# A change to a kernel

A Trainium2 kernel in Tile. Each change is traced through the code before it is run; then its result is given, and at the end why.

## The inputs

From the reference program:

~~~python
D_MODEL = 1024
BATCH = 1
SEQ = 256
DEPTH = 1
DEC_BATCH = 1
DEC_SEQ = 1024
PAST_LEN = 128
HEAD_DIM = 64
A_HEADS = 8
A_KV_HEADS = 2
A_WINDOW = 128
B_GROUPS = ((128, 1), (512, 4), (2048, 16))
B_HEADS_PER_GROUP = 4
B_HEADS = B_HEADS_PER_GROUP * len(B_GROUPS)
N_BIAS_HEADS = A_HEADS + B_HEADS
REL_BUCKETS = 32
REL_MAX_DISTANCE = 1024
D_FF = 4 * D_MODEL
A_Q = A_HEADS * HEAD_DIM
A_KV = A_KV_HEADS * HEAD_DIM
B_W = B_HEADS * HEAD_DIM
B_OUT = B_HEADS_PER_GROUP * HEAD_DIM
IN_COLS = A_Q + 2 * A_KV + 3 * B_W + 2 * D_MODEL
RMS_EPS = 1e-6
NEG_INF = -1e30
kernel_name = 'hybrid_gated_window_dilated_encoder'
_drawn_inputs = setup_inputs
def setup_inputs(seed: int = 0) -> dict:
    key = jax.random.key(seed)
    ks = jax.random.split(key, 14)
    def nrm(k, shape, scale):
        return scale * jax.random.normal(k, shape, jnp.float32)
    return {
        'x_prompt': nrm(ks[0], (BATCH, SEQ, D_MODEL), 1.0),
        'x_sample': nrm(ks[1], (DEC_BATCH, DEC_SEQ, D_MODEL), 1.0),
        'rel_bias': nrm(ks[2], (REL_BUCKETS, N_BIAS_HEADS), 0.5),
        'g_mix': 1.0 + nrm(ks[3], (DEPTH, D_MODEL), 0.05),
        'w_in': nrm(ks[4], (DEPTH, D_MODEL, IN_COLS), D_MODEL ** -0.5),
        'b_gate': nrm(ks[5], (DEPTH, 2 * D_MODEL), 0.1),
        'w_branch_a': nrm(ks[6], (DEPTH, A_Q, D_MODEL), A_Q ** -0.5),
        'w_branch_b': nrm(ks[7], (DEPTH, B_OUT, D_MODEL), B_OUT ** -0.5),
        'w_out': nrm(ks[8], (DEPTH, D_MODEL, D_MODEL), D_MODEL ** -0.5),
        'attn_sink': nrm(ks[9], (DEPTH, A_HEADS), 0.5),
        'g_mlp': 1.0 + nrm(ks[10], (DEPTH, D_MODEL), 0.05),
        'w_up': nrm(ks[11], (DEPTH, D_MODEL, D_FF), D_MODEL ** -0.5),
        'w_down': nrm(ks[12], (DEPTH, D_FF, D_MODEL), D_FF ** -0.5),
        'g_final': 1.0 + nrm(ks[13], (D_MODEL,), 0.05),
    }
def setup_inputs(seed=0):
    import zlib
    import numpy as np
    out = dict(_drawn_inputs(seed))
    spreads = {}
    factors = {'g_mix': 6.058, 'b_gate': 8.0, 'attn_sink': 8.0, 'g_mlp': 4.64}
    for name, (base, spread) in spreads.items():
        noise = np.random.default_rng([zlib.crc32(name.encode()), seed]).standard_normal(out[name].shape)
        drawn = base * np.exp(spread * noise) if base else spread * noise
        out[name] = __import__('jax').numpy.asarray(drawn.astype(out[name].dtype))
    for name, factor in factors.items():
        out[name] = (out[name] * factor).astype(out[name].dtype)
    return out
~~~

## The kernel

This version passes the check below. Parts that the changes do not touch are left out, as marked.

~~~python
from contextlib import ExitStack
import numpy as np
import concourse.bass as bass
import concourse.tile as tile
from concourse import mybir
from concourse._compat import with_exitstack
from concourse.masks import make_identity
F32 = mybir.dt.float32
F32R = mybir.dt.float32r
AF = mybir.ActivationFunctionType
ALU = mybir.AluOpType
P = 128
D = 1024
KC = D // P
# ... lines 15 to 27 left out
N_M, N_Q, N_W, N_Z = 33, 8, 10, 3
# ... lines 29 to 41 left out
def _constants():
# ... lines 43 to 45 left out
    for step, window, same, _, _, length, zero in LINES:
# ... lines 47 to 52 left out
        hots.append((np.arange(BUCKETS + 1)[:, None] == b).astype(np.float32))
    return np.concatenate(hots, axis=1)
def _bands(start, length):
    tiles = []
    for i in range(length // P - 1):
        a = start + P * i
        tiles.append(([(0, P, a + 64, a)], 2 * P, 0))
    e = start + length
    tiles.append(([(0, 64, start, start), (64, 64, e - 64, e - P)], P, 64))
    return tiles
# ... lines 63 to 77 left out
):
# ... lines 79 to 92 left out
    small = ctx.enter_context(tc.tile_pool(name="small", bufs=4))
    slots = ctx.enter_context(tc.tile_pool(name="slots", bufs=N_M))
    psum = ctx.enter_context(tc.tile_pool(name="psum", bufs=1, space=PSUM))
    narrow, narrows = ExitStack(), []
    def slot(name, shape=(P, D), dt=F32):
        return slots.tile(list(shape), dt, name=name, tag="m", bufs=N_M)
    def wslot(name, shape=(P, D), dt=F32):
        return slots.tile(list(shape), dt, name=name, tag="w", bufs=N_W)
    def qslot(name, shape, dt=F32):
        return narrows[0].tile(list(shape), dt, name=name, tag="q", bufs=N_Q)
    def bank(tag, name=None):
        return psum.tile([P, 512], F32, name=name or tag, tag=tag, bufs={"mm": 3, "sc": 2, "pt": 2, "pv": 1}[tag])
# ... lines 105 to 129 left out
        def at(self, k, t0, n, nk=1):
# ... lines 131 to 140 left out
    def mm3(ps, pairs):
        seq = [x for (lh, ll), (rh, rl) in pairs for x in ((ll, rh), (lh, rl), (lh, rh))]
        for i, (a, b) in enumerate(seq):
# ... lines 144 to 146 left out
    def run(gen):
        for _ in gen:
            pass
    specs, ready = [], []
    def spec_cols(src, c):
        specs.append((src[:, :, c : c + P], (P, KC, P), wslot))
    for c in PLAIN:
        spec_cols(w_in3, OFF_G + P * c)
    for c in range(0, KC, 4):
        specs.append((w_b3[:, :, P * c : P * c + 4 * P], (P, 2, 4 * P), wslot))
    for c in range(0, KC, 2):
        specs.append((w_a3[:, :, P * c : P * c + 2 * P], (P, 4, 2 * P), wslot))
    n_out = len(specs)
    for h in range(2):
        for i in range(4):
            specs.append((w_out3[:, 2 * i : 2 * i + 2, 512 * h : 512 * h + 512], (P, 2, 512), wslot))
    specs[n_out + 2] = specs[n_out + 2][:2] + (slot,)
    taken, raws = [0], []
    def fetch():
        src, shape, _ = specs[len(raws)]
        raws.append(wslot("raw", shape))
        nc.sync.dma_start(raws[-1], src)
    def prepare_steps():
        i = len(ready)
        while len(raws) <= i:
            fetch()
        _, shape, make = specs[i]
        hi, lo = make("whi", shape, F32R), make("wlo", shape, F32R)
        ready.append((hi, lo))
        nc.scalar.activation(hi, raws[i], AF.Copy)
        yield
        nc.vector.tensor_tensor(lo, raws[i], hi.bitcast(F32), op=ALU.subtract)
    def prepare():
        for _ in prepare_steps():
            pass
    def weight(ahead=None):
        i = taken[0]
        taken[0] += 1
        while len(ready) < min(len(specs), i + 1 + (AHEAD if ahead is None else ahead)):
            prepare()
        while len(raws) < min(len(PLAIN), len(ready) + 1):
            fetch()
        return ready[i]
    ident = const.tile([P, P], F32, name="ident")
    make_identity(nc, ident)
    eps = const.tile([P, 1], F32, name="eps")
    nc.vector.memset(eps, EPS)
    bg = const.tile([P, 2 * KC], F32, name="bg")
    nsink = const.tile([P, AH], F32, name="nsink")
    tab = const.tile([P, P], F32, name="tab")
    nc.gpsimd.memset(tab, 0.0)
    nm_a = const.tile([P, AH, NT], F32, name="nm_a")
    l_a = const.tile([P, AH, NT], F32, name="l_a")
    flip = [0]
    def copy(out, in_, scale=None):
        flip[0] ^= 1
        if flip[0]:
            nc.scalar.activation(out, in_, AF.Copy, scale=1.0 if scale is None else scale)
        elif scale is None:
            nc.vector.tensor_copy(out, in_)
        else:
            nc.vector.tensor_scalar(out, in_, scale, None, op0=ALU.mult)
    NH = AH + 3 * BH
    scr_b = [dram.tile([T, 2, ROW], F32, name=f"scr_b{g}_") for g in range(3)]
    scr_o = [dram.tile([P, AH * HD], F32, name=f"scr_o{t}") for t in range(NT)]
    scr_x = [dram.tile([P, D], F32, name=f"scr_x{t}") for t in range(NT)]
    scr_u = [dram.tile([P, 7, 4, TH], F32, name=f"scr_u{g}") for g in range(FF // P // 8)]
    lines = {}
    def toeplitz(i, cols, first, lo):
        a = lines[i][:, :, :]
        n, length, zero = LINES[i][4:]
        return bass.AP(a.tensor, a.offset + length * lo + zero + first, [[n * length - 1, P], [length, 2], [1, cols]])
    def line(i, make):
        h0, n, length, _ = LINES[i][3:]
        first = sum(x[5] for x in LINES[:i])
        hs = make("z")[:, :length]
        nc.gpsimd.memset(hs, 0.0)
# ... lines 224 to 230 stand in the diff
        d = dram.tile([n, length], F32, name=f"line{i}")
        nc.gpsimd.dma_start(d, ln[h0 : h0 + n, :])
        wide = dram.tile([P, n, length], F32, name=f"wide{i}")
        nc.gpsimd.dma_start(wide, d[:, :].unsqueeze(0).to_broadcast([P, n, length]))
        lines[i] = wide
        yield
    act = [[None, None] for _ in range(7)]
    hp, xn = {}, {}
    def split_steps(hi, lo, src):
        nc.scalar.activation(hi, src, AF.Copy)
        yield
        nc.vector.tensor_tensor(lo, src, hi.bitcast(F32), op=ALU.subtract)
        yield
    def halves(which, raw):
        for i in range(2):
            act[which][i] = slot("chi", (P, 2, 512), F32R), slot("clo", (P, 2, 512), F32R)
            yield from split_steps(*act[which][i], raw[i])
    def steps_of(gen, n):
        for _ in range(n):
            next(gen, None)
    def left(which, k):
        hi, lo = act[which][k // 2]
        return hi[:, k % 2, :], lo[:, k % 2, :]
    def turned(t, tags=("pt", "pt")):
        banks = []
        for h in range(2):
            ps = bank(tags[h], "tr")
            for i in range(4):
                k = 4 * h + i
                nc.tensor.transpose(ps[:, P * i : P * (i + 1)], xn[t][:, P * k : P * (k + 1)], ident)
            banks.append(ps.rearrange("p (i q) -> p i q", i=4))
        del xn[t]
        return banks
    def six(ps, lefts, rights, first, last, mid=None):
        seq = [x for (lh, ll), (rh, rl) in zip(lefts, rights) for x in ((rl, lh), (rh, ll), (rh, lh))]
        for i, (a, b) in enumerate(seq):
            nc.tensor.matmul(ps, a, b, start=first and i == 0, stop=last and i == len(seq) - 1,
                             skip_group_check=True)
            if mid and i == len(seq) // 2 - 1:
                mid()
    def each(part, sub):
        hi, lo = part
        if sub is None:
            return [(hi[:, k, :], lo[:, k, :]) for k in range(KC)]
        if len(hi.shape) == 4:
            return [(hi[:, sub, k, :], lo[:, sub, k, :]) for k in range(4)]
        return [(hi[:, 4 * sub + k, :], lo[:, 4 * sub + k, :]) for k in range(4)]
    def seven(ps, which, right, sub, first=True, last=True, mid=None):
        six(ps, [left(which, k) for k in range(4)], each(right, sub), first, last, mid)
    def prompt(part, tag="pv", mid=None):
        ps = bank(tag)
        lefts = [(hp[k // 4][0][:, k % 4, :], hp[k // 4][1][:, k % 4, :]) for k in range(KC)]
        six(ps[:, :NP], lefts, each(part, None), True, True, mid)
        return ps
    def right_pair(cols, out, make=wslot, halt=False):
        eng = nc.vector if halt else nc.gpsimd
        raw = [make("raw", (P, KC, P)) for _ in range(2)]
        for i in range(2):
            nc.sync.dma_start(raw[i], cols[i])
        yield
        b11, b21, b12, b22 = raw[0][:, :4], raw[0][:, 4:], raw[1][:, :4], raw[1][:, 4:]
        ta, tb = make("ta", (P, 2, 4, P)), make("tb", (P, 2, 4, P))
        eng.tensor_tensor(tb[:, 0], b12, b11, op=ALU.subtract)
        eng.tensor_tensor(ta[:, 1], b22, b12, op=ALU.subtract)
        if halt:
# ... lines 296 to 299 left out
        for src, shape in ((raw[0], (P, KC, P)), (ta, (P, 2, 4, P)), (tb, (P, 2, 4, P)), (raw[1], (P, KC, P))):
            out.append((wslot("whi", shape, F32R), wslot("wlo", shape, F32R)))
# ... lines 302 to 313 left out
    def load_unit(u):
        st = {}
# ... lines 316 to 325 left out
        st["q"] = [Pair(slot("q", (P, NS), F32R), None) for _ in range(2)]
        for h in range(2):
            for a in range(2):
                nc.sync.dma_start(st["q"][h].s[HALVES[a], :].bitcast(F32), scr_qa[u][a, h, :, :NS])
        if u:
            load_prompt(u, st)
# ... lines 332 to 335 left out
        st["k"], st["v"] = shared["k"], shared["v"]
        return st
    def load_prompt(u, st):
        for h in range(2):
            st["q"][h].p = qslot("qp", (P, NP), F32R)
            for a in range(2):
                nc.sync.dma_start(st["q"][h].p[HALVES[a], :].bitcast(F32), scr_qa[u][a, h, :, NS:])
# ... lines 343 to 346 left out
        b = make("bias", (P, 2, 3 * P))
        nc.gpsimd.dma_start(b, toeplitz(0, 3 * P, -P, 2 * u))
        return b
    def load_bias_b(g, i, t, make):
        b = make("bias", (P, 2, 2 * P), n=2)
        if g == 2:
            nc.gpsimd.dma_start(b[:, :, :P], toeplitz(4, P, 0, 2 * i))
            nc.gpsimd.dma_start(b[:, :, P:], toeplitz(5, P, 0, 2 * i))
            return b, b[:, :, :P], b[:, :, P:]
        if t == 0:
            nc.gpsimd.dma_start(b, toeplitz(g + 1, 2 * P, -64, 2 * i))
            return b, None, None
        flat = b[:, :, :P]
        nc.gpsimd.dma_start(flat, toeplitz(3, P, 0, 2 * i))
        return None, flat, flat
    def values_rows(g, i, kt):
        c = (0, 256, 512 + P)[g] + P * i
        if kt >= 8:
            rows = scr_v[NS:, c : c + P]
            return rows[P * (kt - 8) : P * (kt - 7), :] if g == 0 else rows[kt - 8 :: 2, :]
        rows = scr_v[:NS, c : c + P]
        if g == 0:
            return rows[P * kt : P * kt + P, :]
        return rows[kt // 2 :: 4, :][P * (kt % 2) : P * (kt % 2) + P, :] if g == 1 else rows[kt::8, :]
    def batches():
        out = []
        for g in (2, 1, 0):
            for i in range(2):
                tiles = list(enumerate(_group_tiles(g)))
                while tiles:
                    n = 2 if len(tiles) > 1 and all(len(x[0]) == 1 and x[1] == P for _, x in tiles[:2]) else 1
                    out.append((g, i, tiles[:n]))
                    tiles = tiles[n:]
        return out
    BATCHES = batches()
    def attention_b(make):
        steps = [BATCHES[j : j + 2] for j in range(0, len(BATCHES), 2)]
        n = len(steps)
        held, rows, live, bias = {}, {}, {}, {}
        def load(j):
            if j >= n:
                return
            qk = held[j] = make("qk", (P, 2, 4 * P))
            for b, (g, i, tiles) in enumerate(steps[j]):
                o = 0
                for t, (pieces, W, _) in tiles:
                    for a, (p0, m, qa, ka) in enumerate(pieces):
                        nc.sync.dma_start(qk[:, b, o + p0 : o + p0 + m], scr_qb[g][i][:, qa : qa + m])
                        k = o + P + P * a
                        nc.sync.dma_start(qk[:, b, k : k + W], scr_kb[g][i][:, ka : ka + W])
                    o += 2 * P
                    if t == 0 or (g, t) == (1, 8):
                        bias[j, b] = load_bias_b(g, i, t, make)
        def load_v(j):
            if not 0 <= j < n:
                return
            v = rows[j] = make("v", (P, 2, 2, P))
            for b, (g, i, tiles) in enumerate(steps[j]):
                o = 0
                for t, (pieces, W, _) in tiles:
                    for _, _, _, ka in pieces:
                        for k in range(W // P):
                            nc.sync.dma_start(v[:, b, o, :], values_rows(g, i, ka // P + k))
                            o += 1
        def scores(j):
# ... lines 412 to 423 stand in the diff
                        ps, d = banks[h], HALVES[h]
                        for a, (p0, nq, _, _) in enumerate(pieces):
                            q, k = 2 * P * x + p0, 2 * P * x + P + P * a
# ... lines 427 to 444 stand in the diff
            for b, (_, _, tiles) in enumerate(steps[j]):
                ps = bank("pt")
                a = 2 * sum(W // P for _, (_, W, _) in tiles)
                for k in range(a):
                    nc.tensor.transpose(ps[:, P * k : P * k + P],
                                        s[:, b, k % 2, P * (k // 2) : P * (k // 2) + P], ident)
                out.append((ps, a))
# ... lines 452 to 460 stand in the diff
            for b, (g, i, tiles) in enumerate(steps[j]):
                for x, (t, (pieces, W, _)) in enumerate(tiles):
                    for h in range(2):
                        c = P * (2 * b + x) + HD * h
                        for k in range(W // P):
                            for a, r in enumerate(HALVES):
                                nc.tensor.matmul(pv[r, c : c + HD], pt[:, b, 2 * (x + k) + h, r],
                                                 v[:, b, x + a * (len(pieces) - 1) + k, HALVES[h]],
                                                 start=k == 0, stop=k == W // P - 1)
            return pv, st
        def leave(j, pv, st):
            o = make("o", (P, 4, ROW), n=2)
            for b, (g, i, tiles) in enumerate(steps[j]):
                c, nt = 2 * b, len(tiles)
                if b == 0 or nt != len(steps[j][0][2]) or nt == 1:
                    m = 4 if b == 0 and nt == len(steps[j][1][2]) == 2 else nt
                    copy(o[:, c : c + m, : 2 * HD], pv[:, P * c : P * (c + m)].rearrange("p (x c) -> p x c", c=P))
                    nc.gpsimd.tensor_copy(o[:, c : c + m, 2 * HD :], st[:, c : c + m, :])
                for x, (t, (pieces, _, _)) in enumerate(tiles):
                    for p0, nq, qa, _ in pieces:
                        nc.gpsimd.dma_start(scr_b[g][qa : qa + nq, i, :], o[p0 : p0 + nq, c + x, :])
        load(0)
        yield
        for j in range(n + 2):
# ... lines 485 to 503 stand in the diff
        yield
        yield
        unit0 = load_unit(0), load_bias(0, wslot)
        yield
        for i in range(2):
            h21[i] = slot("hhi", (P, 2, 512), F32R), slot("hlo", (P, 2, 512), F32R)
            for j in range(2):
                nc.sync.dma_start(h21[i][j].bitcast(F32), scr_h[i][:, j])
        prepare()
        yield
    unit0 = None
    first_part = ExitStack()
    first_part.enter_context(tc.manual_schedule(engines=ALL))
    h21 = [None, None]
    def home(t, k):
        return (act[A11], act[A12], h21, act[A22])[2 * (t // 4) + k // 4][k % 4 // 2]
    def h_at(k, t0, n):
        if t0 >= NS:
            (hi, lo), c, q = hp[k // 4], k % 4, slice(t0 - NS, t0 - NS + n)
        else:
            (hi, lo), c, q = home(t0 // P, k), k % 2, slice(t0 % 512, t0 % 512 + n)
        return hi[:, c, q], lo[:, c, q]
    with ExitStack() as pre:
        late = pre.enter_context(tc.tile_pool(name="values", bufs=1))
        def own(name, shape, dt=F32, n=1):
            return late.tile(list(shape), dt, name=name, tag=name, bufs=n)
        xs, sds = {}, {}
        gm = slot("gm")
        NV = (512, 384)
        v_raw, v_parts = {}, {}
        def load_x(t):
            xs[t] = slot("xt")
            nc.sync.dma_start(xs[t], x_rows(t))
        def load_v(v, i):
            raw = v_raw[v, i] = slot("vraw", (P, 2, NV[v]))
            ks = slice(2 * i, 2 * i + 2)
            if v == 0:
                nc.sync.dma_start(raw, w_in3[:, ks, OFF_V : OFF_V + 512])
            else:
                nc.sync.dma_start(raw[:, :, :P], w_in3[:, ks, 640 : 640 + P])
                nc.sync.dma_start(raw[:, :, P:], w_in3[:, ks, OFF_V + 512 : OFF_V + 768])
        def split_v(v, i):
            if v == 0:
                hi, lo = wslot("vhi", (P, 2, 512), F32R), wslot("vlo", (P, 2, 512), F32R)
            else:
                hi, lo = own("v2", (P, 2, 384), F32R, 8), own("v2", (P, 2, 384), F32R, 8)
            split(hi, lo, v_raw.pop((v, i)))
            v_parts[v, i] = hi, lo
        def square(t):
            xn[t] = slot("xn")
            ss = small.tile([P, 1], F32, name="ss")
            nc.scalar.activation(xn[t], xs[t], AF.Square, accum_out=ss)
            sds[t] = small.tile([P, 1], F32, name="sd")
            nc.scalar.activation(sds[t], ss, AF.Sqrt, bias=eps, scale=1.0 / D)
        def scale(t):
            rs = small.tile([P, 1], F32, name="rs")
            nc.vector.reciprocal(rs, sds.pop(t))
            nc.vector.scalar_tensor_tensor(xn[t], xs.pop(t), rs, gm, op0=ALU.mult, op1=ALU.mult)
        def two(name):
            return [slot(name, (P, 2, 512)) for _ in range(2)]
        def turn(t):
            if t in (0, 4):
                for x in (act[A11], act[A12]) if t == 0 else (h21, act[A22]):
                    for i in range(2):
                        x[i] = slot("hhi", (P, 2, 512), F32R), slot("hlo", (P, 2, 512), F32R)
# ... lines 569 to 571 left out
            banks = turned(t, ("pt", "sc"))
            yield
            jobs = []
            for h in range(2):
                if t >= 8:
                    cols = slice(P * (t - 8), P * (t - 7))
                    jobs.append((hp[h], cols, banks[h]))
                    continue
                cols = slice(P * (t % 4), P * (t % 4) + P)
                for i in range(2):
                    jobs.append((home(t, 4 * h + 2 * i), cols, banks[h][:, 2 * i : 2 * i + 2, :]))
            for (hi, _), cols, src in jobs:
                nc.scalar.activation(hi[:, :, cols], src, AF.Copy)
            for (hi, lo), cols, src in jobs:
# ... lines 586 to 593 left out
            for i in range(2):
                p0, p1 = (banks[h][:, 2 * i : 2 * i + 2, :] for h in range(2))
# ... lines 596 to 604 left out
        def values(t, v, ps, ks=range(KC)):
            n = NV[v]
            for k in ks:
                lh, ll = h_at(k, P * t, P)
                rh, rl = (x[:, k % 2, :] for x in v_parts[v, k // 2])
                for j, (a, b) in enumerate(((lh, rh), (lh, rl), (ll, rh))):
# ... lines 611 to 622 left out
        load_v(0, 0)
        load_v(0, 1)
        load_x(2)
        load_v(0, 2)
        load_v(0, 3)
# ... lines 628 to 632 left out
        load_v(1, 0)
        load_v(1, 1)
        load_x(6)
        load_x(7)
        load_v(1, 2)
        load_v(1, 3)
        load_x(8)
        load_x(9)
        warm = small.tile([P, 1], F32, name="sd")
# ... lines 642 to 658 left out
        pss = [bank("mm", "v") for _ in range(2)]
# ... lines 660 to 671 left out
        nc.vector.tensor_scalar(nsink, nsink, -1.0, None, op0=ALU.mult)
# ... lines 673 to 676 left out
        for t in range(2, NT):
# ... lines 678 to 690 left out
            ps = bank("mm", "v")
# ... lines 692 to 702 left out
        side = more()
# ... lines 704 to 706 left out
        for t in (4, 5, 6, 7, 8, 9, 0, 1, 2, 3):
            ps = bank("mm", "v")
            values(t, 1, ps)
            steps_of(side, 3)
            evac(t, 1, ps)
        run(side)
    if True:
        both = first_part.enter_context(tc.tile_pool(name="both", bufs=1))
        ticks, stores = [0], []
# ... lines 716 to 718 left out
        def store(dst, src):
            stores.append((ticks[0], dst, src))
        def flush(all_=False):
            while stores and (all_ or stores[0][0] < ticks[0]):
                nc.sync.dma_start(*stores.pop(0)[1:])
        class Rows:
# ... lines 725 to 733 left out
            def sum(self, t0, n, ps, other):
                out, a, b = self.views(t0, n, ps, other)
                nc.vector.scalar_tensor_tensor(out, a, self.scale, b, op0=ALU.mult, op1=ALU.add)
# ... lines 737 to 739 left out
        class Parts:
# ... lines 741 to 747 left out
            def sum(self, t0, n, ps, other):
                nc.vector.scalar_tensor_tensor(other, ps, self.scale, other, op0=ALU.mult, op1=ALU.add)
                split(*self.pieces(t0, n), other)
            def direct(self, t0, n, ps):
                hi, lo = self.pieces(t0, n)
                nc.scalar.activation(hi, ps[:, :n], AF.Copy, scale=self.scale)
                nc.vector.scalar_tensor_tensor(
                    lo, ps[:, :n], self.scale, hi.bitcast(F32), op0=ALU.mult, op1=ALU.subtract)
# ... lines 756 to 758 left out
                self.c = c
            def sum(self, t0, n, ps, other):
                z = stage("z")
                nc.vector.tensor_tensor(z, ps, other, op=ALU.add)
                store(scr_g[self.c][:, t0 : t0 + n], z)
            def direct(self, t0, n, ps):
                z = stage("z")[:, :n]
                nc.scalar.activation(z, ps[:, :n], AF.Copy)
                store(scr_g[self.c][:, t0 : t0 + n], z)
        def out_of(c):
            if c < 512:
                return Parts(scr_qa[c // P], 0.125)
            if c == 512:
                return Parts(scr_ka, 1.0)
            if c >= OFF_G:
                return Gate((c - OFF_G) // P)
            queries = c < OFF_K
            g, i = divmod((c - (OFF_Q if queries else OFF_K)) // P, 2)
            return Rows((scr_qb if queries else scr_kb)[g][i], g, 0.125 if queries else 1.0)
        def pair(b, parts, cols, nxt, hooks, beside):
            one, two = (out_of(c) for c in cols)
            x, y = bank("mm", "x"), bank("mm", "y")
            np_ = []
            nb = right_pair([w_in3[:, :, c : c + P] for c in nxt], np_, halt=True) if nxt else iter(())
            seven(x, A11, parts[0], 0, last=False, mid=beside)
            c1 = stage("c")
            nc.scalar.activation(c1, x, AF.Copy, scale=one.scale)
            steps_of(b, 2)
            beside()
            seven(y, A12, parts[0], 1, mid=beside)
            one.sum(0, 512, y, c1)
            steps_of(b, 2)
            beside()
            pa = prompt(parts[0], "mm", beside)
            next(nb, None)
            next(hooks, None)
            one.direct(NS, NP, pa)
            beside()
            seven(x, S2, parts[1], 0, False, False, beside)
            c2 = stage("c")
            nc.scalar.activation(c2, x, AF.Copy, scale=one.scale)
            steps_of(b, 2)
            beside()
            z = bank("mm", "z")
            seven(z, S3, parts[1], 1, last=False, mid=beside)
            c7 = stage("c")
            nc.scalar.activation(c7, z, AF.Copy, scale=two.scale)
            beside()
            next(hooks, None)
            def halfway():
                beside()
                steps_of(nb, 1)
            seven(x, S1, parts[2], 0, False, False, halfway)
            two.sum(512, 512, x, c7)
            steps_of(nb, 1)
            beside()
            next(hooks, None)
            seven(z, A22, parts[2], 1, False, mid=beside)
            one.sum(512, 512, z, c2)
            steps_of(nb, 2)
            beside()
            next(hooks, None)
            seven(x, S4, parts[3], 1, False, mid=beside)
            two.direct(0, 512, x)
            beside()
# ... lines 824 to 835 stand in the diff
        for j in range(len(PAIRS)):
            if j == len(PAIRS) - 1:
                hooks = entering()
            else:
                hooks = line((4, 5, 2, 3, 1, 0)[j], stage) if j < len(LINES) else iter(())
            b, p = pair(b, p, PAIRS[j], PAIRS[j + 1] if j + 1 < len(PAIRS) else None, hooks, tick)
        run(att_b)
        flush(True)
    first_part.close()
    narrows.append(narrow.enter_context(tc.tile_pool(name="narrows", bufs=N_Q)))
    merged = {}
    if True:
        att_pool = ExitStack()
        att = att_pool.enter_context(tc.tile_pool(name="att", bufs=3))
        def a3(name, shape=(P, 2, 3 * P), n=3, dt=F32):
            return att.tile(list(shape), dt, name=name, tag=name, bufs=n)
        tiles = []
        for t in range(NT):
            s0, m = (0, 8) if t < 8 else (8, 2)
            lo, hi = max(t - 1, s0), min(t + 1, s0 + m - 1)
            tiles.append((lo, P * (hi - lo + 1), P * (lo - t + 1)))
        live, units = {}, {}
        def scores(u, t):
            st, bias = units[u]
            lo, W, c0 = tiles[t]
            s = a3("s")
            m = small.tile([P, 2], F32, name="m", tag="m")
            nm, l = nm_a[:, 2 * u : 2 * u + 2, t], l_a[:, 2 * u : 2 * u + 2, t]
            for h in range(2):
                ps = bank("sc")
                q = st["q"][h][:, P * t : P * t + P]
                nc.tensor.matmul(ps[:, :W], q, st["k"][1][:, P * lo : P * lo + W], start=True, stop=False)
                nc.tensor.matmul(ps[:, :W], q, st["k"][0][:, P * lo : P * lo + W], start=False, stop=True)
                nc.vector.tensor_tensor_reduce(
                    s[:, h, :W], ps[:, :W], bias[:, h, c0 : c0 + W], 1.0, -3.0e38,
                    op0=ALU.add, op1=ALU.max, accum_out=m[:, h : h + 1],
                )
            nc.vector.scalar_tensor_tensor(nm, m, -1.0, nsink[:, 2 * u : 2 * u + 2], op0=ALU.mult, op1=ALU.min)
            for h in range(2):
                nc.scalar.activation(
                    s[:, h, :W], s[:, h, :W], AF.Exp, bias=nm[:, h : h + 1], accum_out=l[:, h : h + 1]
                )
            live[u, t] = s
        def transposes(u, t):
            W = tiles[t][1]
            s = live[u, t]
            pt = a3("pt", (P, 6, P), 2)
            jobs = [(b, h) for b in range(W // P) for h in range(2)]
            banks = []
            for i, (b, h) in enumerate(jobs):
                if i % 4 == 0:
                    banks.append((i, min(len(jobs), i + 4), bank("pt")))
                ps = banks[-1][2]
                nc.tensor.transpose(ps[:, P * (i % 4) : P * (i % 4) + P], s[:, h, P * b : P * b + P], ident)
            for i, e, ps in banks:
                copy(pt[:, i:e, :], ps[:, : P * (e - i)].rearrange("p (i q) -> p i q", q=P))
            live[u, t] = pt
        def values_of(u, t):
            lo, W, _ = tiles[t]
            pt = live.pop((u, t))
            v, rest = units[u][0]["v"]
            pv = bank("pv")
            for h in range(2):
                for b in range(W // P):
                    k = lo + b
                    src = v[:, k, HALVES[u // 2]] if k < 8 else rest[:, k - 8, HALVES[u // 2]]
                    for rows_ in HALVES:
                        nc.tensor.matmul(pv[rows_, HD * h : HD * h + HD], pt[:, 2 * b + h, rows_], src,
                                         start=b == 0, stop=b == W // P - 1)
            o = a3("o", (P, P), 4)
            copy(o, pv[:, :P])
# ... lines 907 to 913 left out
        def logits():
            for c in PLAIN:
                hi, lo = weight()
                for t0, n in BLOCKS[::2] + BLOCKS[1:2]:
                    ps = bank("mm")
# ... lines 919 to 940 left out
        def merge(i, t):
            r = rows_b.pop((i, t))
            nm, ls = r[:, :, :, 2 * HD : 2 * HD + 2], r[:, :, :, 2 * HD + 2 :]
            mm = small.tile([P, 2, 2], F32, name="mm_", tag="m")
            nc.vector.tensor_tensor(mm, nm[:, :, 0], nm[:, :, 1], op=ALU.min)
            nc.vector.tensor_tensor(mm, mm, nm[:, :, 2], op=ALU.min)
            e = small.tile([P, 2, 3, 2], F32, name="e", tag="e", bufs=2)
            nc.vector.tensor_tensor(e, mm.unsqueeze(2).to_broadcast([P, 2, 3, 2]), nm, op=ALU.subtract)
            nc.scalar.activation(e, e, AF.Exp)
            z = small.tile([P, 2, 3, 2], F32, name="z", tag="z", bufs=2)
            nc.vector.tensor_tensor(z, e, ls, op=ALU.mult)
# ... lines 952 to 954 left out
            nc.vector.tensor_tensor(e, e, z[:, :, 0].unsqueeze(2).to_broadcast([P, 2, 3, 2]), op=ALU.mult)
            yield
            for j in range(2):
                o = r[:, j, :, : 2 * HD].rearrange("p g (h d) -> p g h d", h=2)
                nc.vector.tensor_tensor(o, o, e[:, j].unsqueeze(3).to_broadcast([P, 3, 2, HD]), op=ALU.mult)
# ... lines 960 to 966 left out
        def merges_of(seq):
            load_rows(*seq[0])
            for n, x in enumerate(seq):
# ... lines 970 to 975 left out
    if True:
# ... lines 977 to 979 left out
        def turn_merged(t, tag="sc"):
# ... lines 981 to 983 left out
            ps = bank(tag)
# ... lines 985 to 987 left out
            parts = []
            for j in range(2):
                hi, lo = (x.at(j, P * t, P).rearrange("p (q m) -> p q m", m=k) for x in (ob_hi, ob_lo))
                parts.append((hi, lo, ps[:, P * j : P * j + P].rearrange("p (m q) -> p q m", m=k)))
            banks_t["b", t] = parts
            for hi, _, src in parts:
                nc.scalar.activation(hi, src, AF.Copy)
        def low_b(t):
            for hi, lo, src in banks_t.pop(("b", t)):
# ... lines 997 to 1001 left out
        def divide(t):
            o = rows_o[t]
            nc.vector.tensor_tensor(o, o, l_a[:, :, t].unsqueeze(2).to_broadcast([P, AH, HD]), op=ALU.mult)
        def turn_a(t):
# ... lines 1006 to 1008 left out
            o = rows_o.pop(t)
            ps = bank("pt")
# ... lines 1011 to 1015 left out
            parts = [(o_hi.at(k, P * t, P, per), o_lo.at(k, P * t, P, per), p3[:, k : k + per, :])
                     for k in range(0, 4, per)]
            banks_t["a", t] = parts
            for hi, _, src in parts:
                nc.scalar.activation(hi, src, AF.Copy)
        def low_a(t):
            for hi, lo, src in banks_t.pop(("a", t)):
# ... lines 1023 to 1070 left out
        run(merges)
# ... lines 1072 to 1074 left out
        jobs = [(x, b, c) for b in range(3) for x in "ba" for c in range(KC if x == "b" else 4)]
        jobs += [("a", b, c) for b in range(3) for c in range(4, KC)]
        sgs = {}
        def load_gate(i):
            if i < len(jobs):
                x, b, c = jobs[i]
# ... lines 1081 to 1086 left out
        def open_gate(i):
            if i < len(jobs):
                c = jobs[i][2] + KC * (jobs[i][0] == "b")
# ... lines 1090 to 1111 left out
        run(fill)
        load_gate(4)
        load_gate(5)
        side = {0: [(turn_a, 0)], 1: [(low_a, 0), (turn_a, 1)], 2: [(low_a, 1), (turn_merged, 4)],
# ... lines 1116 to 1122 left out
        for i, (x, b, c) in enumerate(jobs):
# ... lines 1124 to 1129 left out
            for f, t in side.get(i, ()):
# ... lines 1131 to 1141 left out
            ps = bank("mm")
            run(mm3(ps[:, :n], [((hi[:, k, cols], lo[:, k, cols]), tuple(y.at(k, t0, n) for y in src))
# ... lines 1144 to 1146 left out
            m, sg = mT.at(c, t0, n), sgs.pop(i)
            if x == "b":
                nc.vector.tensor_tensor(m, ps[:, :n], sg, op=ALU.mult)
            else:
                nc.vector.tensor_tensor(sg, ps[:, :n], sg, op=ALU.mult)
# ... lines 1152 to 1158 left out
    def turn_prompt(t, tags=("pt", "pt")):
# ... lines 1160 to 1163 left out
        banks = turned(t, tags)
        yield
        for h in range(2):
            nc.scalar.activation(hp_raw[h][:, :, cols], banks[h], AF.Copy)
    def split_prompt():
        for h in range(2):
            hp[h] = slot("phi", (P, 4, NP), F32R), slot("plo", (P, 4, NP), F32R)
            split(*hp[h], hp_raw.pop(h))
    def turn_sample(t):
# ... lines 1173 to 1176 left out
        banks = turned(t)
        yield
        for h in range(2):
            for i in range(2):
                nc.scalar.activation(raws_h[half, h][i][:, :, cols], banks[h][:, 2 * i : 2 * i + 2, :], AF.Copy)
# ... lines 1182 to 1199 left out
    def second_pair(out):
# ... lines 1201 to 1204 left out
        def parts(src):
            out.append((wslot("whi", src.shape, F32R), wslot("wlo", src.shape, F32R)))
            return split_steps(*out[-1], src)
        yield from parts(raw[0])
# ... lines 1209 to 1214 left out
        yield from parts(ta)
        nc.vector.tensor_tensor(tb[:, 1], b21, ta[:, 0], op=ALU.subtract)
        yield from parts(tb)
        yield from parts(raw[1])
    def right_up(j, out, make=wslot):
        return right_pair([w_up3[:, :, c : c + P] for c in (2 * P * j, 2 * P * j + P)], out, make)
    with ExitStack() as pre:
# ... lines 1222 to 1236 left out
        for hh in range(2):
            sl = slice(512 * hh, 512 * hh + 512)
            ws = [weight(0) for _ in range(4)]
            for t in range(NT):
                m = m_parts.pop(t)
                ps = bank("mm")
                run(mm3(ps, [(m[k], (ws[k // 2][0][:, k % 2, :], ws[k // 2][1][:, k % 2, :]))
# ... lines 1244 to 1256 left out
                turning = (turn_sample if t < 9 else turn_prompt)(t - 1) if t else iter(())
# ... lines 1258 to 1260 left out
                ss = small.tile([P, 1], F32, name="ss")
                nc.scalar.activation(xn[t], x2[t], AF.Square, accum_out=ss)
                sd = small.tile([P, 1], F32, name="sd")
# ... lines 1264 to 1267 left out
                rs = small.tile([P, 1], F32, name="rs")
                nc.vector.reciprocal(rs, sd)
                nc.vector.scalar_tensor_tensor(xn[t], x2[t], rs, gm, op0=ALU.mult, op1=ALU.mult)
# ... lines 1271 to 1275 left out
        run(sums)
        run(halves(S2, combined[S2]))
# ... lines 1278 to 1283 left out
    class Down:
        def __init__(self):
            self.blocks, self.sums, self.raw, self.rights, self.lefts = {}, {}, {}, {}, {}
            self.t, self.tags, self.late, self.banks, self.rs = {}, 0, None, {}, {}
# ... lines 1288 to 1302 left out
        def combine(self, n, g):
            at = lambda k, h: self.blocks[g, k, h]
            if n == 0:
                self.t[g] = [slot("t1", (P, 2, 512)) for _ in range(2)]
                jobs = self.t[g], at(0, 1), at(0, 0)
            elif n == 2:
                jobs = self.t[g], at(1, 1), self.t[g]
            elif n == 3:
                jobs = at(0, 1), at(1, 1), at(0, 1)
            elif n == 5:
                jobs = self.t[g], at(1, 0), self.t[g]
            else:
                return
            for o, a, b in zip(*jobs):
# ... lines 1317 to 1328 left out
        def fetch(self, n, g):
# ... lines 1330 to 1333 left out
            raw.append(slot("uraw", (P, 4, P)))
            nc.sync.dma_start(raw[2], scr_u[g][:, i, :, 512:])
        def left(self, n, g, k):
# ... lines 1337 to 1343 left out
            self.lefts.setdefault((n, g), []).append((hi, lo))
# ... lines 1345 to 1398 left out
        def bank(self, n, t, first):
            if first and n not in (2, 3):
                tag = ("mm", "pt", "sc", "mm", "pt", "sc", "mm", "pv")[self.tags % 8]
                self.tags += 1
                self.banks[t] = bank(tag, "dn")
            return self.banks[t]
        def square(self, c, t):
            junk, row = wslot("junk", (P, 512)), self.row(c, t)
            nc.scalar.activation(junk, self.total(c, t), AF.Square, accum_out=self.sq[:, row, c % 2 : c % 2 + 1])
            if c % 2:
                v = self.total(c, t)
                nc.gpsimd.tensor_tensor(v, v, self.gf[:, 512:], op=ALU.mult)
        def spread(self, c, t):
# ... lines 1412 to 1414 left out
            self.rs[row] = small.tile([P, 1], F32, name="sd")
            nc.scalar.activation(self.rs[row], sq[:, 0:1], AF.Sqrt, bias=eps, scale=1.0 / D)
        def scale(self, c, t):
            row = self.row(c, t)
            rs = small.tile([P, 1], F32, name="rs")
# ... lines 1420 to 1423 left out
            nc.vector.scalar_tensor_tensor(a, a, rs, self.gf[:, :512], op0=ALU.mult, op1=ALU.mult)
            nc.sync.dma_start(y_rows(row)[:, :512], a)
        def go(self):
            with tc.tile_pool(name="down", bufs=1) as self.late:
                for s, (n, g) in enumerate(JOBS):
                    if s == len(JOBS) - 14:
                        self.gf = wslot("gf")
                        nc.sync.dma_start(self.gf, g_final.partition_broadcast(P))
                        self.sq = small.tile([P, NT, 2], F32, name="sqs", tag="sqs", bufs=1)
                    final = TO[n][0] if n > 4 and g == NG - 1 else None
                    side = self.ahead(s)
                    for t in range(5):
                        ps = self.bank(n, t, g % 2 == 0)
                        six(ps, self.rights[n, g], [self.at(n, g, t, k) for k in range(4)],
                            g % 2 == 0 and n not in (2, 3), g % 2 == 1 and n not in (1, 2))
                        next(side, None)
# ... lines 1440 to 1456 left out
    with ExitStack() as pre:
        late = pre.enter_context(tc.tile_pool(name="stage", bufs=1))
        def stage(name, n, bufs=1):
# ... lines 1460 to 1463 left out
        def relu2_sum(out, ps, other):
            nc.vector.tensor_tensor(out, ps, other, op=ALU.add)
            nc.vector.scalar_tensor_tensor(out, out, 0.0, out, op0=ALU.max, op1=ALU.mult)
        opened = {}
        def first_two(j, parts):
            x, y = bank("mm", "x"), bank("pt", "y")
            seven(x, A11, parts[0], 0, last=False)
            c1 = stage("c7", 512)
            nc.scalar.activation(c1, x, AF.Copy)
            seven(y, A12, parts[0], 1)
            opened[j] = x, y, c1
        def up(j, b, parts, hooks):
            def prompt_out(ps, dst):
                for i, d in enumerate(dst):
# ... lines 1478 to 1481 left out
            if j == 1:
                x, y, c1 = opened.pop(j)
                z = bank("sc", "z")
            else:
                x, y, z = bank("mm", "x"), bank("pt" if j else "sc", "y"), bank("sc", "z")
                seven(x, A11, parts[0], 0, last=False)
# ... lines 1488 to 1491 left out
                seven(y, A12, parts[0], 1)
# ... lines 1493 to 1495 left out
            if j:
                pa = prompt(parts[0])
# ... lines 1498 to 1502 left out
            seven(x, S2, parts[1], 0, False, False)
# ... lines 1504 to 1511 left out
            seven(z, S3, parts[1], 1, last=False)
# ... lines 1513 to 1515 left out
            seven(x, S1, parts[2], 0, False, False)
# ... lines 1517 to 1522 left out
            seven(z, A22, parts[2], 1, False)
# ... lines 1524 to 1531 left out
            seven(x, S4, parts[3], 1, False)
            relu2(u12[:, :512], x)
            next(hooks, None)
            if not j:
                steps_of(nb, 1)
                prompt_out(prompt(parts[0]), (u11, u21))
                steps_of(nb, 2)
            prompt_out(prompt(parts[3], "pv" if j else "mm"), (u12, u22))
# ... lines 1540 to 1548 left out
        def entering():
            run(halves(S3, combined[S3]))
            yield
            run(turn_prompt(9))
            combine_last(0)
            yield
            run(halves(S1, combined[S1]))
            yield
            run(halves(A22, combined[A22]))
# ... lines 1558 to 1560 left out
            run(halves(S4, combined[S4]))
# ... lines 1562 to 1567 left out
        for j in range(last + 1):
            b = up(j, *b, entering() if not j else down.begin() if j == last else iter(()))
# ... lines 1570 to 1573 left out
def kernel(**inputs):
# ... lines 1575 to 1578 left out
    for name, a in [(n, inputs[n]) for n in _INS] + [("hot", _constants())]:
        a = np.ascontiguousarray(a)
        arrays[f"in_{name}_dram"] = a
        args.append(nc.dram_tensor(f"in_{name}_dram", a.shape, mybir.dt.from_np(a.dtype), kind="ExternalInput").ap())
    for i, (shape, dtype) in enumerate(_OUTS):
        dt = mybir.dt.from_np(np.dtype(dtype))
        args.append(nc.dram_tensor(f"out_{i}_dram", shape, dt, kind="ExternalOutput").ap())
# ... lines 1586 to 1589 left out
~~~

## The check

Each version is built for the chip and then run in the instruction-level simulator with its race detector on. The run must end, and the outputs must be finite and agree with the reference within bounds. A version can fail by a data race, a semaphore race, a deadlock, NaN or inf, wrong values, a read of memory that it has not written, or a refusal by the build. The simulator fills memory that was never written with NaN and refuses most reads of bytes that still belong to an earlier tile. Tile gives a tile its slot at its first write; tiles of one tag take their slots in the order in which the code first writes them, while other ready work may be reordered; a deadlock over slots is found when the kernel is built.

## Change 1, to the kernel above

~~~diff
--- before.py
+++ after.py
@@ -224,7 +224,7 @@
         nc.gpsimd.dma_start(hs[: BUCKETS + 1, :], hot[:, first : first + length])
         yield
         yield
-        ps = bank("pt", "line")
+        ps = bank("pv", "line")
         nc.tensor.matmul(ps[:, :length], tab, hs, start=True, stop=True)
         ln = make("z")[:NH, :length]
         nc.vector.tensor_copy(ln, ps[:NH, :length])
@@ -412,12 +412,12 @@
             qk = held.pop(j)
             s = make("s", (P, 2, 2, 2 * P))
             st = small.tile([P, 4, 4], F32, name="st", tag="st", bufs=4)
-            nc_ = []
+            parts = []
             banks = [bank("sc") for _ in range(2)]
             for b, (g, i, tiles) in enumerate(steps[j]):
                 whole, *flat = bias[max(x for x in bias if x <= (j, b))]
-                jobs = []
                 for x, (t, (pieces, W, c0)) in enumerate(tiles):
+                    jobs = []
                     bt = whole[:, :, c0 : c0 + W] if c0 is not None else flat[pieces[0][2] >= NS]
                     c = P * (2 * b + x)
                     for h in range(2):
@@ -427,18 +427,17 @@
                             nc.tensor.matmul(ps[p0 : p0 + nq, c : c + W], qk[d, b, q : q + nq],
                                              qk[d, b, k : k + W], start=True, stop=True)
                         jobs.append((s[:, b, h, P * x : P * x + W], ps[:, c : c + W], bt[:, h, :], 2 * b + x, h))
-                nc_.append((jobs, len(tiles)))
+                    parts.append(jobs)
             live[j] = s, st
-            return [exponentials(st, b, *x) for b, x in enumerate(nc_)]
-        def exponentials(st, b, jobs, nt):
-            m = small.tile([P, 2, 2], F32, name="m", tag="m")
+            return [(st, jobs) for jobs in parts]
+        def exponentials(st, jobs):
+            m = small.tile([P, 2], F32, name="m", tag="m")
             for d, src, bt, x, h in jobs:
                 nc.vector.tensor_tensor_reduce(d, src, bt, 1.0, -3.0e38, op0=ALU.add, op1=ALU.max,
-                                               accum_out=m[:, x - 2 * b, h : h + 1])
-            nc.vector.tensor_scalar(st[:, 2 * b : 2 * b + nt, :2], m[:, :nt, :], -1.0, None, op0=ALU.mult)
+                                               accum_out=m[:, h : h + 1])
+            nc.vector.tensor_scalar(st[:, x, :2], m, -1.0, None, op0=ALU.mult)
             for d, _, _, x, h in jobs:
                 nc.scalar.activation(d, d, AF.Exp, bias=st[:, x, h : h + 1], accum_out=st[:, x, 2 + h : 3 + h])
-            yield
         def transposes(j):
             s, st = live[j]
             out = []
@@ -452,9 +451,10 @@
             return out
         def turned_rows(j, banks):
             pt = make("pt", (P, 2, 4, P))
+            live[j] = pt, live[j][1]
             for b, (ps, a) in enumerate(banks):
                 copy(pt[:, b, :a, :], ps[:, : P * a].rearrange("p (i q) -> p i q", q=P))
-            live[j] = pt, live[j][1]
+                yield
         def values_of(j):
             (pt, st), v = live.pop(j), rows.pop(j)
             pv = bank("pv")
@@ -485,19 +485,18 @@
             banks = transposes(j - 1) if 0 <= j - 1 < n else None
             out = values_of(j - 2) if 0 <= j - 2 < n else None
             posts = scores(j) if j < n else []
-            if banks:
-                turned_rows(j - 1, banks)
-            for p in posts[:1]:
-                run(p)
-            yield
-            if out:
-                leave(j - 2, *out)
-            for p in posts[1:]:
-                run(p)
-            yield
-            load_v(j - 1)
-            load(j + 1)
-            yield
+            side = turned_rows(j - 1, banks) if banks else iter(())
+            for k in range(8):
+                if k == 0 and out:
+                    leave(j - 2, *out)
+                if 0 < k <= len(posts):
+                    exponentials(*posts[k - 1])
+                if k == 1:
+                    load_v(j - 1)
+                    load(j + 1)
+                if k in (5, 6):
+                    next(side, None)
+                yield
     def entering():
         nonlocal unit0
         fetch()
@@ -824,12 +823,10 @@
             two.direct(NS, NP, prompt(parts[3], "mm", beside))
             beside()
             return nb, np_
-        turns_b = [18 * 2 + 1] + [18 * 2 + 7 + 8 * j + x for j in range(len(BATCHES) // 2 + 2) for x in range(3)]
         def tick():
             ticks[0] += 1
             flush()
-            if turns_b and ticks[0] >= turns_b[0]:
-                turns_b.pop(0)
+            if ticks[0] == 18 * 2 + 1 or ticks[0] > 18 * 2 + 5:
                 next(att_b, None)
         b, p = iter(()), parts0
         att_b = attention_b(stage)
~~~

### Trace

1. The hunks in order.
 - `line`: its bank moves from tag "pt" (2 buffers) to "pv" (1 buffer).
 - `scores`: `jobs` becomes one list per tile, gathered in `parts`; it returns `(st, jobs)` tuples and emits no softmax work.
 - `exponentials`: becomes a plain function for one tile; `m` goes from [P,2,2] to [P,2] and the negation writes `st[:, x, :2]`.
 - `turned_rows`: becomes a generator, one `copy` per batch, with `live[j]` set at its start.
 - Main loop: 8 yields per step in place of 3. `leave` is at k=0, softmax at k=1 to 4, loads at k=1, copies out of "pt" at k=5 and 6.
 - `tick`: `turns_b` goes; att_b advances at tick 37 and at every tick above 41.

2. Tick arithmetic. `pair` calls `beside` 18 times: positions 1 to 5 come before the first `next(hooks, None)`, 6 to 10 before the second, 11 and 12 before the third, 13 and 14 before the fourth, 15 to 18 after. Formerly step j ran at 43+8j, 44+8j and 45+8j. Now step j runs at 42+8j to 49+8j. The period is still 8; only the phase inside a step moves. Any leftover would be drained by `run(att_b)`, as before.

3. Does the single "pv" bank deadlock between `line` and `values_of`? In `line`, the third advance emits the matmul into `ps` and the vector copy out of it, with no yield between. In att_b, `out = values_of(j - 2)` and `leave(j - 2, *out)` at k=0 also lie in one advance, and `leave` holds the copy out of `pv`. The two spans cannot interleave, since hooks run between ticks. Each new writer follows the previous owner's last reader in program order. The printed `prompt` calls in `pair` use "mm", so "pv" has no other owner there. Closed.

4. Why "pt" had to be vacated: `transposes(j-1)` takes a "pt" bank for each of up to two batches at k=0, and these are held until k=5 and 6. Both buffers are then taken for about six ticks. A `line` bank there would be placed behind copies issued later; with "pv" it is not. The next `transposes(j)` comes at k=0 of the following step, after both copies. The last step drains similarly: at j=n, `side` still covers n-1.

5. Generator protocol. First `next(side)` at k=5 allocates `pt`, sets `live[j-1]` and copies batch 0; the second at k=6 copies batch 1. With a single batch the first `next` suffices. `values_of(j-1)` pops `live[j-1]` in the following step and finds `pt`. Could `transposes(j-1)` run after the replacement? It unpacks `s, st = live[j]` when called at k=0, before k=5. The order is right.

6. The per-tile softmax. A step has at most two batches of two tiles, so `posts` has at most 4 entries, and `0 < k <= len(posts)` with k to 7 covers all of them. Within one `jobs` list both entries carry the same `2 * b + x`, h=0 and 1, so after the first loop `x` is that index and `st[:, x, :2]` is [P,2], matching `m`. The Exp reads `st[:, x, h : h + 1]` after that write, with Tile ordering VectorE to ScalarE. For b=1, x is 2 or 3, inside [P,4,4]. Reads of `st` and `s` by the next step follow k=4. `m` has the pool's 4 buffers and each is consumed at once.

7. "sc" banks: two are written at k=0 and read through k=4; the next `scores` is at k=0 of the next step. Each vector reduce reads one PSUM input and an SBUF bias, which is legal. The Trainium skill's PSUM page allows one PSUM tensor input for VectorE, and that holds here. Tile serialises later matmuls on the same bank.

8. `beside` is called in the middle of an accumulation by `mid()`. The inserted att_b matmuls go to "pt", "pv" and "sc", while the open group is in "mm". The skill's PSUM page makes `first_mm` clear only the bank written, in its quadrants, so the open sum keeps its bits.

9. Loads now precede later softmax reads. `load(j + 1)` at k=1 comes before `exponentials` of posts 1 to 3, which read the current bias tile, and bias has `n=2`. The printed row patterns suggest 10 single-piece tiles for g=2 (5 batches per i), then for g=1 eight singles plus one pair per i; `_group_tiles` itself is left out. On that reading bias loads sit at batches 0, 5, 10, 18, 19, 27, 28 and 38. Batches 18 and 19 are both in step 9, so `load(9)` in step 8 takes two slots: batch 5's, which is finished, and batch 10's, which post 1 of step 8 reads at k=2.

10. Is that a cycle? The Pool DMA waits for the k=2 vector reduce. That reduce needs "sc" matmuls already issued on PE and the old bias, and nothing later on Pool. The step-8 loads fall at tick 42+64+1=107, position 17 of pair 5; the reduce is at 108. No hook lies between positions 17 and 18, so no Pool memset for `line` can be trapped between them. For other positions, `hs` precedes its matmul by two hook calls, positions 5 to 12, longer than the k=1 to k=4 window. The DMA delays and then proceeds; Tile's release wait covers the slot, so the old bias is not overwritten early.

11. Other bias transitions: batch 28 loads in step 13 into the slot last read by batch 26, which is post 0 and is issued just before the load at k=1. Batch 10 replaces batch 0's, last read in step 2. Both close.

12. Earlier DRAM reads. `load(j+1)` moves from tick 45+8j to 43+8j. Are the rows stored by then? `load(0)` stays at tick 37, after pairs 0 and 1 and a `flush`. On the counts above `load(5)`, first for g=1, is at tick 75; four pairs end at 72, and `flush` at 72 issues their remaining stores. g=0 begins with step 14, tick 147, past pair 5's end at 108. `PAIRS` is left out, but the line order 4,5,2,3,1,0 agrees with g order 2,1,0. Line 2 is made near tick 48, line 3 near 66, line 1 near 84, before their loads.

13. Operand tiles. `qk` for j+1 is loaded after `scores(j)` emitted its reads; `load_v(j-1)` follows `values_of(j-2)`. `o` and `st` keep their order: `leave(j-2)` reads `st` of three live at most, out of 4.

14. Weighing. No certain fault appears. The riskiest new access is the bias DMA traced ahead of the remaining reads of the old bias; it is closed by `if 0 < k <= len(posts)`, whose reduces depend on nothing behind that DMA. The unprinted tile lists and stage sizes leave a little doubt, chiefly of a deadlock. The forecast is a pass.

Verdict before the run: it passes the check (chance of passing: 82 in 100).

### Result

The version passed the check.

## Why change 1 passed

A near version deadlocked:

~~~text
DeadlockException: Deadlock detected!
Tile line_2146 (needed by I-2147, InstMatmult from kernel.py::228) is waiting for a slot of tag 'pt' of pool 'psum' (bufs=2); all of that tag's slots are held by pt_2101, pt_2106.
If the tiles on a line above must be live at the same time, raise bufs= for their tag or give some of them another tag.
  line 1583, in kernel: with tile.TileContext(nc) as tc:
~~~

From that version to this one:

~~~diff
--- before.py
+++ after.py
@@ -225,5 +225,5 @@
         yield
         yield
-        ps = bank("pt", "line")
+        ps = bank("pv", "line")
         nc.tensor.matmul(ps[:, :length], tab, hs, start=True, stop=True)
         ln = make("z")[:NH, :length]
@@ -488,12 +488,12 @@
             side = turned_rows(j - 1, banks) if banks else iter(())
             for k in range(8):
-                if k < 4 and k < len(posts):
-                    exponentials(*posts[k])
+                if k == 0 and out:
+                    leave(j - 2, *out)
+                if 0 < k <= len(posts):
+                    exponentials(*posts[k - 1])
                 if k == 1:
-                    if out:
-                        leave(j - 2, *out)
                     load_v(j - 1)
                     load(j + 1)
-                if k in (4, 5):
+                if k in (5, 6):
                     next(side, None)
                 yield
~~~

The easiest place to break was a PSUM bank that one `att_b` advance takes and a later one frees, with `line` asking for the same tag in between.

`transposes(j - 1)` takes up to two "pt" banks at k=0. Their copies come at k=5 and 6, at 4 and 5 in the near version. In pair 3, `line` reaches its bank after the twelfth tick of the pair, tick 66. Since 66 = 42 + 8·3, step 3 has just run k=0.

The near version takes `bank("pt", "line")` there. Its message has `line_2146` waiting for a 'pt' slot, all held by `pt_2101, pt_2106`. The copies that would free them come later in the code, likely stuck, directly or through other waits (`copy` alternates ScalarE and VectorE), behind `line`'s own vector copy under `manual_schedule`. The message names the holders, not the whole cycle.

`bank("pv", "line")` avoids those banks. By the same reasoning it should need the second edit as well: at tick 66 `values_of(1)` has also just taken the sole "pv" bank, and the near version reads it out at k=1, after the hook. With `if k == 0 and out: leave(j - 2, *out)`, take and copy lie in one advance. "pv" for `line` with `leave` left at k=1 is not run.

The rule, one tag's slots being claimed in code order, comes from the check's text; the message is consistent with it.

On a chip. No chip run of this version is shown, and a pass in the simulator leaves that open.

The trace in hindsight. The forecast was right. Steps 3 and 4 decided it: step 4 says why "pt" had to be vacated, step 3 why the single "pv" bank is free at every hook. The recount agrees: 18 calls of `beside` per pair, the third hook after the twelfth, step j at ticks 42+8j to 49+8j. Step 4 does not fix the first meeting point, which is tick 66, k=0 of step 3. Steps 9, 11 and 12 rest on `_group_tiles` and `PAIRS`, which are left out. The result settles their doubt for this build and simulation: neither the bias load at k=1 nor the earlier DRAM reads caused a deadlock or a detected race.

To carry over. When a generator change keeps a PSUM bank live across yields, check at the tick where another generator takes a bank of that tag whether all its slots are held with their freeing copies still later in the code. Make the same check for the tag that generator is moved to.
